# A change to a kernel

A Trainium2 kernel in Tile for eight cores. Each change is traced through the code before it is run; then its result is given, and at the end why.

## The inputs

From the reference program:

~~~python
D_MODEL = 1024
BATCH = 1
SEQ = 512
DEPTH = 1
DEC_BATCH = 1
DEC_SEQ = 1024
PAST_LEN = 128
N_FOURIER_GROUPS = 4
FOURIER_GROUP_DIM = 128
FOURIER_WIDTH = N_FOURIER_GROUPS * FOURIER_GROUP_DIM
N_RET_HEADS = 8
RET_QK_DIM = 64
RET_V_DIM = 128
RET_QK_WIDTH = N_RET_HEADS * RET_QK_DIM
RET_V_WIDTH = N_RET_HEADS * RET_V_DIM
CHUNK = 128
ROPE_THETA = 10000.0
D_FF = 2816
CONV_WIDTH = 3
NORM_EPS = 1e-6
GN_EPS = 1e-5
IN_SPLITS = [FOURIER_WIDTH, RET_QK_WIDTH, RET_QK_WIDTH, RET_V_WIDTH, RET_V_WIDTH, D_MODEL, D_MODEL]
IN_WIDTH = sum(IN_SPLITS)
kernel_name = "hybrid_fnet_retention_convglu_encoder"
_drawn_inputs = setup_float32
def setup_float32(seed: int = 0) -> dict:
    key = jax.random.key(0)
    ks = jax.random.split(key, 16)
    f32 = jnp.float32
    gamma0 = 1.0 - 2.0 ** (-5.0 - np.arange(N_RET_HEADS, dtype=np.float32))
    logit0 = jnp.asarray(np.log(gamma0 / (1.0 - gamma0)).astype(np.float32))
    decay_logit = logit0[None, None, :] + 0.05 * jax.random.normal(ks[7], (DEPTH, 2, N_RET_HEADS), f32)
    return {
        "x_prompt": jax.random.normal(ks[0], (BATCH, SEQ, D_MODEL), f32),
        "x_sample": jax.random.normal(ks[1], (DEC_BATCH, DEC_SEQ, D_MODEL), f32),
        "norm1_g": 1.0 + 0.02 * jax.random.normal(ks[2], (DEPTH, D_MODEL), f32),
        "w_in": jax.random.normal(ks[3], (DEPTH, D_MODEL, IN_WIDTH), f32) * D_MODEL ** -0.5,
        "w_four_proj": jax.random.normal(ks[4], (DEPTH, FOURIER_WIDTH, D_MODEL), f32) * FOURIER_WIDTH ** -0.5,
        "w_ret_proj": jax.random.normal(ks[5], (DEPTH, RET_V_WIDTH, D_MODEL), f32) * RET_V_WIDTH ** -0.5,
        "w_out": jax.random.normal(ks[6], (DEPTH, D_MODEL, D_MODEL), f32) * D_MODEL ** -0.5,
        "ret_decay_logit": decay_logit,
        "norm2_g": 1.0 + 0.02 * jax.random.normal(ks[8], (DEPTH, D_MODEL), f32),
        "w_up": jax.random.normal(ks[9], (DEPTH, D_MODEL, 2 * D_FF), f32) * D_MODEL ** -0.5,
        "conv_w": jax.random.normal(ks[10], (DEPTH, CONV_WIDTH, D_FF), f32) * CONV_WIDTH ** -0.5,
        "conv_b": 0.01 * jax.random.normal(ks[11], (DEPTH, D_FF), f32),
        "w_down": jax.random.normal(ks[12], (DEPTH, D_FF, D_MODEL), f32) * D_FF ** -0.5,
        "final_norm_g": 1.0 + 0.02 * jax.random.normal(ks[13], (D_MODEL,), f32),
    }
def setup_float32(seed=0):
    import zlib
    import numpy as np
    out = dict(_drawn_inputs(seed))
    spreads = {}
    factors = {'norm1_g': 3.409, 'norm2_g': 4.077, 'conv_b': 23.395, 'final_norm_g': 7.509}
    for name, (base, spread) in spreads.items():
        noise = np.random.default_rng([zlib.crc32(name.encode()), seed]).standard_normal(out[name].shape)
        drawn = base * np.exp(spread * noise) if base else spread * noise
        out[name] = __import__('jax').numpy.asarray(drawn.astype(out[name].dtype))
    for name, factor in factors.items():
        out[name] = (out[name] * factor).astype(out[name].dtype)
    return out
def setup_inputs():
    return {k: jnp.asarray(v).astype(jnp.bfloat16) for k, v in setup_float32(0).items()}
~~~

## The kernel

This version passes the check below. Parts that the changes do not touch are left out, as marked.

~~~python
import math
import ml_dtypes
import numpy as np
import concourse.bass as bass
import concourse.tile as tile
from concourse import mybir
from concourse.libnrt import (
    PhysicalAddress,
    get_dma_mask_from_physical,
    logical_to_physical_core_id,
)
BF = mybir.dt.bfloat16
F32 = mybir.dt.float32
I32 = mybir.dt.int32
AF = mybir.ActivationFunctionType
OP = mybir.AluOpType
AX = mybir.AxisListType
NCOL = 1542
# ... lines 19 to 22 left out
def _tables():
# ... lines 24 to 26 left out
    c, s = np.cos(ang), np.sin(ang)
    cq, sq = c / 8, s / 8
    rope = np.concatenate([cq, cq, c, c, -sq, sq, -s, s], axis=1)
    t["rope"] = rope.reshape(8, 128, 256).transpose(1, 0, 2).astype(ml_dtypes.bfloat16)
    def seq(n):
        a = 2 * np.pi * ((np.arange(n)[:, None] * np.arange(n)[None, :]) % n) / n
        k = n // 128
        tab = np.stack([np.cos(a), -np.sin(a)], 0).reshape(2, k, 128, n)
        return tab.transpose(2, 0, 1, 3).astype(ml_dtypes.bfloat16)
    t["fs"] = seq(512)
    t["fp"] = seq(256)
    p1 = 2 * np.pi * np.arange(512) / 1024
    p2 = 2 * np.pi * np.arange(256) / 512
    tw = np.concatenate(
        [np.cos(p1).reshape(4, 128), np.cos(p2).reshape(2, 128), np.sin(p1).reshape(4, 128), np.sin(p2).reshape(2, 128)], 0
    )
    t["tw"] = tw.T.astype(np.float32)
    a = 2 * np.pi * ((np.arange(128)[:, None] * np.arange(128)[None, :]) % 128) / 128
    cc, ss = np.cos(a) / math.sqrt(128), np.sin(a) / math.sqrt(128)
    t["ch"] = np.concatenate(
        [cc[:, :64], ss[:, :64], cc[:, 64:], ss[:, 64:]], 1
    ).astype(ml_dtypes.bfloat16)
# ... lines 49 to 56 stand in the diff
    taken = 0
    out = {}
    order = sorted(range(8), key=lambda r: bin(get_dma_mask_from_physical(src_phys, dst_phys[r])).count("1"))
    for r in order:
        free = get_dma_mask_from_physical(src_phys, dst_phys[r]) & ~taken
        es = [e for e in range(16) if free >> e & 1][:2]
        assert len(es) == 2
        m = sum(1 << e for e in es)
# ... lines 65 to 67 left out
def kernel(tc: tile.TileContext, ins: dict, outs: list) -> None:
    nc = tc.nc
    tabs = {k: nc.inline_tensor(v, name="tab_" + k) for k, v in _tables().items()}
    x_p, x_s = ins["x_prompt"], ins["x_sample"]
    w_in = ins["w_in"]
    pid = nc.partition_id()
# ... lines 74 to 76 left out
    ):
        A1, A2, BB, CC = 0, 49408, 49408 + 90112, 49408 + 90112 + 49152
        cnt = [0]
        def at(off, shape, dt, name):
            return big.tile(shape, dt, name=name, offset=off)
        class Bump:
            def __init__(self, off, end):
                self.off, self.end = off, end
            def __call__(self, shape, dt, name):
                n = int(np.prod(shape[1:])) * mybir.dt.size(dt)
                n = (n + 31) // 32 * 32
                t = at(self.off, shape, dt, name)
                self.off += n
                assert self.off <= self.end, (name, self.off, self.end)
                return t
        def mm(shape=(128, 512)):
            cnt[0] += 1
            return ps.tile(list(shape), F32, name=f"mm{cnt[0]}", tag="mm", bufs=5)
        def tr():
            cnt[0] += 1
            return ps.tile([128, 8, 128], BF, name=f"tr{cnt[0]}", tag="tr", bufs=3)
        c = Bump(CC, CC + 24128)
        ident = c([128, 128], BF, "ident")
        ones = c([128, 128], BF, "ones")
        vecs = c([128, 128], F32, "vecs")
        xo = c([128, 8, 196], BF, "xo")
        uo = c([128, 8, 196], BF, "uo")
        sgr = c([128, 8, 196], BF, "sgr")
        ta = c([128, 8, 196], BF, "ta")
# ... lines 106 to 113 stand in the diff
        o_raw = a.off
        wf = a([128, 8, 128], BF, "wf")
        wqk = a([128, 8, 128], BF, "wqk")
        wv = a([128, 8, 128], BF, "wv")
        qq = at(o_raw, [128, 12, 128], BF, "qq")
        zk = at(o_raw + 3072, [128, 12, 128], BF, "zk")
# ... lines 120 to 148 stand in the diff
        rbuf = a([128, NCOL], BF, "rbuf")
        wg = [at(BB + 8192 * i, [128, 8, 512], BF, f"wg{i}") for i in range(6)]
        wfour = at(A1 + 24672, [128, 4, 1024], BF, "wfour")
        wret = at(A1 + 24672 + 8192, [128, 8, 1024], BF, "wret")
        wout = at(A1, [128, 8, 1024], BF, "wout")
        sc = nc.scalar
        sy = nc.sync
# ... lines 156 to 197 stand in the diff
            y0 = ti.bitcast(F32)
            src = y0
            for _ in range(2):
                ve.tensor_tensor(out=t, in0=src, in1=src, op=OP.mult)
# ... lines 202 to 262 stand in the diff
            for k in range(8):
                pe.transpose(p[:, k, :], xt[t][:, 128 * k : 128 * (k + 1)], ident[:])
            sc.activation(out=sqs[:], in_=xt[t][:], func=AF.Square, accum_out=ssq[:, t : t + 1])
            ve.tensor_copy(out=xT[:, :, coff[t] : coff[t] + 128], in_=p[:])
        def rst(lo, hi):
# ... lines 268 to 274 stand in the diff
                pe.matmul(
                    p[:, 0:384], lhsT=xT[:, k, coff[t] : coff[t] + 128], rhs=wall[:, k, :], start=k == 0, stop=k == 7
                )
            sc.activation(out=proj[:, t, :], in_=p[:, 0:384], func=AF.Copy, scale=rstd[:, t : t + 1])
        rcnt = [0]
        def ropes(t0, c0):
            a_, b_ = rtmp[2 * (rcnt[0] % 2)], rtmp[2 * (rcnt[0] % 2) + 1]
            rcnt[0] += 1
            src = proj[:, t0 : t0 + 4, 128:256]
            ve.tensor_tensor(out=a_[:], in0=src, in1=rope[:, c0 : c0 + 4, 0:128], op=OP.mult)
            s5 = proj[:, t0 : t0 + 4, 128:256].rearrange("p t (a h d) -> p t a h d", a=2, h=2)
            r5 = rope[:, c0 : c0 + 4, 128:256].rearrange("p t (a h d) -> p t a h d", a=2, h=2)
            b5 = b_[:].rearrange("p t (a h d) -> p t a h d", a=2, h=2)
# ... lines 288 to 299 stand in the diff
            p = tr()
            for i in range(4):
# ... lines 302 to 316 stand in the diff
            )
        def ret_states(t0, n):
            kvs = []
            for g in range(n // 4):
                p = mm()
                for i in range(4):
                    t = t0 + 4 * g + i
                    pe.matmul(p[:, 128 * i : 128 * (i + 1)], lhsT=kfb[:, t, :], rhs=proj[:, t, 256:384], start=True, stop=True)
                kvs.append(p)
            def kv(i, lo):
                return kvs[i // 4][lo : lo + 64, 128 * (i % 4) : 128 * (i % 4 + 1)]
            for i in range(n - 1):
                ve.scalar_tensor_tensor(
                    out=S[0:64, t0 + i + 1, :], in0=S[0:64, t0 + i, :], scalar=g128[0:64], in1=kv(i, 0), op0=OP.mult, op1=OP.add
                )
                b = n - 1 - i
                ve.scalar_tensor_tensor(
                    out=S[64:128, t0 + b - 1, :], in0=S[64:128, t0 + b, :], scalar=g128[64:128], in1=kv(b, 64),
                    op0=OP.mult, op1=OP.add,
                )
            sc.activation(out=Sb[:, t0 : t0 + n, :], in_=S[:, t0 : t0 + n, :], func=AF.Copy)
        ocnt = [0]
        def ret_out(t0):
            u = ocnt[0] % 2
            ocnt[0] += 1
            o = mm()
            for i in range(4):
                t = t0 + i
                sl = o[:, 128 * i : 128 * (i + 1)]
                pe.matmul(sl, lhsT=sT[:, t, :], rhs=proj[:, t, 256:384], start=True, stop=False)
# ... lines 347 to 363 stand in the diff
            f0 = proj[:, t0 : t0 + h, 0:128]
            f1 = proj[:, t0 + h : t0 + n, 0:128]
            lc, ls = lhsC[:, l0 : l0 + h, :], lhsS[:, l0 : l0 + h, :]
            ve.tensor_tensor(out=lc[:, :, 0:64], in0=f0[:, :, 0:64], in1=f1[:, :, 0:64], op=OP.add)
            ve.tensor_tensor(out=ls[:, :, 0:64], in0=f0[:, :, 64:128], in1=f1[:, :, 64:128], op=OP.add)
            o, m1, m2 = (ftm[:, i, 0:h, :] for i in range(3))
            gp.tensor_tensor(out=o, in0=f0, in1=f1, op=OP.subtract)
            ve.tensor_tensor(out=m1, in0=o, in1=tw[:, l0 : l0 + h].unsqueeze(2).to_broadcast([128, h, 128]), op=OP.mult)
            ve.tensor_tensor(out=m2, in0=o, in1=tw[:, 6 + l0 : 6 + l0 + h].unsqueeze(2).to_broadcast([128, h, 128]), op=OP.mult)
            ve.tensor_tensor(out=lc[:, :, 64:128], in0=m1[:, :, 0:64], in1=m2[:, :, 64:128], op=OP.subtract)
            ve.tensor_tensor(out=ls[:, :, 64:128], in0=m2[:, :, 0:64], in1=m1[:, :, 64:128], op=OP.add)
            p = mm()
            N = 64 * n
            for k in range(h):
                pe.matmul(p[:, 0:N], lhsT=lc[:, k, :], rhs=tab[:, 0, k, :], start=k == 0, stop=False)
                pe.matmul(p[:, 0:N], lhsT=ls[:, k, :], rhs=tab[:, 1, k, :], start=False, stop=k == h - 1)
            yv = ybuf[:, s0 : s0 + 2 * N].rearrange("p (m two) -> p m two", two=2)
# ... lines 381 to 412 stand in the diff
            for arm in tc.SwitchCoreId([mybir.EngineType.Pool], n=256):
                h = arm.logical % 8
                base = arm.logical - h
                phys = [logical_to_physical_core_id(base + r, node_id_4=arm.node_id_4, trn_type="TRN2") for r in range(8)]
                masks = _a2a_masks(arm.pa.phys, phys)
                trs = []
                for r in range(8):
                    pa = PhysicalAddress.from_phys(phys[r])
                    def dst(ap):
                        return bass.Dst(ap, rid=pa.rid, pnc=pa.pnc, write_sem=cc.sems[0].sem)
                    hp = 64 * (h % 2)
                    ps0, ss0 = PB - 1 + 64 * r, SB - 1 + 128 * r
                    trs.append(
                        bass.RemoteDMATransfer(
                            dma_engine_mask=masks[r],
                            pieces=[
                                ([ybuf[:, ps0 : ps0 + 66]], [dst(yrecv[hp : hp + 64, h // 2, 0:66])]),
                                ([ybuf[:, ss0 : ss0 + 130]], [dst(yrecv[hp : hp + 64, h // 2, 66:196])]),
                                ([rbuf[:, ps0 : ps0 + 66]], [dst(rrecv[:, h, 0:66])]),
                                ([rbuf[:, ss0 : ss0 + 130]], [dst(rrecv[:, h, 66:196])]),
                            ],
                            alu_op=bass.HOSTGEN_ALU_COPY,
                        )
# ... lines 436 to 459 stand in the diff
                mt = m + e
                for k in range(8):
                    pe.matmul(
                        p[:, 196 * e : 196 * (e + 1)], lhsT=wg[mt // 4][:, k, 128 * (mt % 4) : 128 * (mt % 4 + 1)],
                        rhs=uo[:, k, :], start=k == 0, stop=k == 7,
                    )
            dst_t = (sgr, ta, tb)[m // 8]
            j = m % 8
            p3 = p[:, 0:392].rearrange("p (e n) -> p e n", e=2)
            sc.activation(out=dst_t[:, j : j + 2, :], in_=p3, func=AF.Tanh, scale=0.5)
            if m < 8:
# ... lines 471 to 481 stand in the diff
                pe.matmul(p[:, 0:196], lhsT=wfour[:, k, 128 * m : 128 * (m + 1)], rhs=yrecv[:, k, :], start=k == 0, stop=k == 3)
            for k in range(8):
                pe.matmul(p[:, 196:392], lhsT=wret[:, k, 128 * m : 128 * (m + 1)], rhs=rrecv[:, k, :], start=k == 0, stop=k == 7)
            ve.scalar_tensor_tensor(out=ta[:, m, :], in0=ta[:, m, :], scalar=1.0, in1=p[:, 0:196], op0=OP.add, op1=OP.mult)
# ... lines 486 to 503 stand in the diff
            g = at(A2 + 8192 * i, [128, 8, 256], BF, f"wug{i}")
            v = at(A2 + 8192 * i + 4096, [128, 8, 256], BF, f"wuv{i}")
            sy.dma_start(out=g[:], in_=wu_k[:, :, 256 * i : 256 * (i + 1)])
            sy.dma_start(out=v[:], in_=wu_k[:, :, 2816 + 256 * i : 2816 + 256 * (i + 1)])
            wu.append((g, v))
        wd = []
        wd_k = ins["w_down"][0].rearrange("(k p) n -> p k n", p=128)
        for i in range(11):
            d = at(A1 + 4096 * i, [128, 2, 1024], BF, f"wd{i}")
# ... lines 513 to 532 stand in the diff
            for k in range(8):
# ... lines 534 to 599 stand in the diff
~~~

## The check

Each version is built for the chip and then run in the instruction-level simulator with its race detector on. The run must end, and the outputs must be finite and agree with the reference within bounds. A version can fail by a data race, a semaphore race, a deadlock, NaN or inf, wrong values, a read of memory that it has not written, or a refusal by the build. The simulator fills memory that was never written with NaN and refuses most reads of bytes that still belong to an earlier tile. Tile gives a tile its slot at its first write; tiles of one tag take their slots in the order in which the code first writes them, while other ready work may be reordered; a deadlock over slots is found when the kernel is built. The race detector takes semaphore waits and drains, with what follows from them, as order. Queue order serves between TensorE's matmuls and transposes, except in the row-tile case below; on another engine it does not order a compute instruction's write after an earlier compute instruction's read, whatever the distance. It also counts as data races, when nothing orders them, two engines on one PSUM bank and 32-partition quadrant, reads included; two matmuls from different row tiles of one tiling mode into one bank and quadrant; and two Pool instructions in which different Q7 cores both read or both write the same 16 partitions, the cores being counted from each operand's start partition. A wait on an engine's compute instruction covers its earlier compute instructions. Most reads of SBUF or PSUM bytes last written under another tensor's name are refused, padding included.

## Change 1, to the kernel above

~~~diff
--- before.py
+++ after.py
@@ -49,8 +49,9 @@
     j = np.arange(128)[:, None].astype(np.float64)
     i = np.arange(128)[None, :].astype(np.float64)
     eq = np.where(j < 64, i + 1, 128 - i)
-    pos = np.concatenate([eq, np.maximum(i - j, 0), np.maximum(j - i, 0), 127 - j, j], 1)
+    pos = np.concatenate([eq, np.maximum(i - j, 0), np.maximum(j - i, 0), 127 - j, j, t.pop("tw")], 1)
     t["pos"] = pos.astype(np.float32)
+    t["pair"] = (np.equal.outer(np.arange(128) % 64, np.arange(128) % 64) / 1024).astype(np.float32)
     t["id"] = np.eye(128).astype(ml_dtypes.bfloat16)
     return t
 def _a2a_masks(src_phys, dst_phys):
@@ -106,8 +107,10 @@
         tb = c([128, 8, 196], BF, "tb")
         yrecv = c([128, 4, 196], BF, "yrecv")
         rrecv = c([128, 8, 196], BF, "rrecv")
-        fing = c([128, 1024], BF, "fing")
-        small = c([128, 64], F32, "small")
+        fing = c([128, 512], BF, "fing")
+        small = c([128, 128], F32, "small")
+        pair = c([128, 128], F32, "pair")
+        lgb = c([128, 2], BF, "lgb")
         xT = at(A1, [128, 8, NCOL], BF, "xT")
         xt = [at(A1 + 24672 + 2048 * i, [128, 1024], BF, f"xt{i}") for i in range(12)]
         a = Bump(A2, A2 + 90112)
@@ -120,29 +123,32 @@
         o_t = a.off
         wfT = a([128, 8, 128], BF, "wfT")
         vrows = a([128, 128], BF, "vrows")
+        vrows1 = a([128, 128], BF, "vrows1")
         chn = a([128, 128], BF, "chn")
         kfb = a([128, 12, 128], BF, "kfb")
         wall = a([128, 8, 384], BF, "wall")
         fsT = a([128, 2, 4, 512], BF, "fsT")
         fpT = a([128, 2, 2, 256], BF, "fpT")
-        tw = a([128, 12], F32, "tw")
         lhsC = a([128, 6, 128], BF, "lhsC")
         lhsS = a([128, 6, 128], BF, "lhsS")
         ftm = a([128, 3, 4, 128], BF, "ftm")
         rope = a([128, 8, 256], BF, "rope")
         rtmp = [a([128, 4, 128], BF, f"rtmp{i}") for i in range(4)]
-        pos = a([128, 386], F32, "pos")
+        pos = a([128, 398], F32, "pos")
+        tw = pos[:, 386:398]
+        own_r = a([128, 3, 196], F32, "own_r")
+        own_i = a([128, 196], F32, "own_i")
+        dtm = a([128, 128], F32, "dtm")
         qdec = a([128, 128], BF, "qdec")
         dmat = a([128, 128], BF, "dmat")
         proj = a([128, 12, 384], BF, "proj")
-        qqT = a([128, 12, 128], BF, "qqT")
-        zkT = a([128, 12, 128], BF, "zkT")
+        qkT = a([128, 3, 8, 128], BF, "qkT")
         qfbT = a([128, 12, 128], BF, "qfbT")
         sT = a([128, 12, 128], BF, "sT")
         S = a([128, 12, 128], F32, "S")
         Sb = a([128, 12, 128], BF, "Sb")
         o_osq = a.off
-        osq = [a([128, 4, 128], F32, f"osq{i}") for i in range(2)]
+        osq = [a([128, 4, 128], BF, f"osq{i}") for i in range(2)]
         sqs = at(o_osq, [128, 1024], BF, "sqs")
         rtok = [a([128, 4, 128], BF, f"rtok{i}") for i in range(2)]
         ybuf = a([64, NCOL], BF, "ybuf")
@@ -156,42 +162,45 @@
         ve = nc.vector
         gp = nc.gpsimd
         pe = nc.tensor
-        sy.dma_start(out=ident[:], in_=tabs["id"][:, :])
-        for i in range(8):
-            sy.dma_start(out=xt[i][:], in_=x_s[0, 128 * i : 128 * (i + 1), :])
-        for i in range(4):
-            sy.dma_start(out=xt[8 + i][:], in_=x_p[0, 128 * i : 128 * (i + 1), :])
-        ve.memset(vrows[:], 0.0)
-        sc.dma_start(out=vrows[0:8, :], in_=ins["norm1_g"][0].rearrange("(k p) -> k p", p=128))
-        sc.dma_start(out=vrows[8:16, :], in_=ins["norm2_g"][0].rearrange("(k p) -> k p", p=128))
-        sc.dma_start(out=vrows[16:82, :], in_=ins["conv_w"][0].flatten().rearrange("(k p) -> k p", p=128))
-        sc.dma_start(out=vrows[82:104, :], in_=ins["conv_b"][0].rearrange("(k p) -> k p", p=128))
-        w_k = w_in[0].rearrange("(k p) n -> p k n", p=128)
-        sc.dma_start(out=wf[:], in_=w_k[:, :, bass.ds((pid // 2) * 128, 128)])
-        sc.dma_start(out=wqk[:, :, 0:64], in_=w_k[:, :, bass.ds(pid * 64 + 512, 64)])
-        sc.dma_start(out=wqk[:, :, 64:128], in_=w_k[:, :, bass.ds(pid * 64 + 1024, 64)])
-        sc.dma_start(out=wv[:], in_=w_k[:, :, bass.ds(pid * 128 + 1536, 128)])
-        sc.dma_start(out=chn[:], in_=tabs["ch"][:, bass.ds((pid % 2) * 128, 128)])
-        lgx = small[:, 0:2]
-        lgb = at(CC + 24064, [128, 2], BF, "lgb")
-        sc.dma_start(out=lgb[:], in_=ins["ret_decay_logit"][0].rearrange("a b -> b a").to_broadcast([128, 2]))
-        sc.dma_start(out=pos[:], in_=tabs["pos"][:, :])
-        sc.dma_start(out=rope[:], in_=tabs["rope"][:, :, :])
-        sc.dma_start(out=tw[:], in_=tabs["tw"][:, :])
-        sc.dma_start(out=fsT[:], in_=tabs["fs"][:, :, :, :])
-        sc.dma_start(out=fpT[:], in_=tabs["fp"][:, :, :, :])
-        sc.dma_start(out=fing[:], in_=ins["final_norm_g"].rearrange("(o n) -> o n", o=1).to_broadcast([128, 1024]))
-        ve.memset(ones[:], 1.0)
-        gp.memset(zk[:], 0.0)
         gp.memset(S[:], 0.0)
         for lo, hi in ((0, 2), (514, 516), (1540, 1542)):
             gp.memset(xT[:, :, lo:hi], 0.0)
             gp.memset(ybuf[:, lo:hi], 0.0)
             gp.memset(rbuf[:, lo:hi], 0.0)
-        for i in range(6):
+        w_k = w_in[0].rearrange("(k p) n -> p k n", p=128)
+        ve.memset(vrows1[:], 0.0)
+        ve.memset(ones[:], 1.0)
+        ve.memset(vrows[:], 0.0)
+        sc.dma_start(out=vrows1[0:8, :], in_=ins["norm1_g"][0].rearrange("(k p) -> k p", p=128))
+        sc.dma_start(out=lgb[:], in_=ins["ret_decay_logit"][0].rearrange("a b -> b a").to_broadcast([128, 2]))
+        sc.dma_start(out=wf[:], in_=w_k[:, :, bass.ds((pid // 2) * 128, 128)])
+        sc.dma_start(out=wqk[:, :, 0:64], in_=w_k[:, :, bass.ds(pid * 64 + 512, 64)])
+        sc.dma_start(out=wqk[:, :, 64:128], in_=w_k[:, :, bass.ds(pid * 64 + 1024, 64)])
+        sc.dma_start(out=wv[:], in_=w_k[:, :, bass.ds(pid * 128 + 1536, 128)])
+        sy.dma_start(out=ident[:], in_=tabs["id"][:, :])
+        for i in range(3):
+            sy.dma_start(out=xt[i][:], in_=x_s[0, 128 * i : 128 * (i + 1), :])
+        sy.dma_start(out=chn[:], in_=tabs["ch"][:, bass.ds((pid % 2) * 128, 128)])
+        for i in range(3, 5):
+            sy.dma_start(out=xt[i][:], in_=x_s[0, 128 * i : 128 * (i + 1), :])
+        sy.dma_start(out=pos[:], in_=tabs["pos"][:, :])
+        for i in range(5, 8):
+            sy.dma_start(out=xt[i][:], in_=x_s[0, 128 * i : 128 * (i + 1), :])
+        sy.dma_start(out=rope[:], in_=tabs["rope"][:, :, :])
+        for i in range(4):
+            sy.dma_start(out=xt[8 + i][:], in_=x_p[0, 128 * i : 128 * (i + 1), :])
+        sy.dma_start(out=wg[0][:], in_=w_k[:, :, 2560:3072])
+        sy.dma_start(out=fsT[:], in_=tabs["fs"][:, :, :, :])
+        sy.dma_start(out=wg[1][:], in_=w_k[:, :, 3072:3584])
+        sy.dma_start(out=fpT[:], in_=tabs["fp"][:, :, :, :])
+        sy.dma_start(out=vrows[8:16, :], in_=ins["norm2_g"][0].rearrange("(k p) -> k p", p=128))
+        sy.dma_start(out=vrows[16:82, :], in_=ins["conv_w"][0].flatten().rearrange("(k p) -> k p", p=128))
+        sy.dma_start(out=vrows[82:104, :], in_=ins["conv_b"][0].rearrange("(k p) -> k p", p=128))
+        for i in range(2, 6):
             sy.dma_start(out=wg[i][:], in_=w_k[:, :, 2560 + 512 * i : 2560 + 512 * (i + 1)])
         sy.dma_start(out=wfour[:], in_=ins["w_four_proj"][0].rearrange("(k p) n -> p k n", p=128))
         sy.dma_start(out=wret[:], in_=ins["w_ret_proj"][0].rearrange("(k p) n -> p k n", p=128))
+        sy.dma_start(out=wout[:], in_=ins["w_out"][0].rearrange("(k p) n -> p k n", p=128))
         ncount = [0]
         def newton(y, v, t, ti):
             ve.tensor_scalar(out=ti, in0=v.bitcast(I32), scalar1=-0.5, scalar2=float(0x5F3759DF), op0=OP.mult, op1=OP.add)
@@ -202,61 +211,71 @@
                 ve.scalar_tensor_tensor(out=t, in0=t, scalar=-0.5, in1=v, op0=OP.mult, op1=OP.mult)
                 ve.scalar_tensor_tensor(out=y, in0=t, scalar=1.5, in1=src, op0=OP.add, op1=OP.mult)
                 src = y
-        vp = tr()
-        pe.transpose(vp[:, 0, :], vrows[:], ident[:])
-        ve.tensor_copy(out=vecs[:], in_=vp[:, 0, :])
-        g1 = vecs[:, 0:8]
+        g1 = vecs[:, 104:112]
         g2 = vecs[:, 8:16]
+        lgx = small[:, 0:2]
+        lab = small[:, 2:4]
+        lg = small[:, 4:6]
+        lgq = small[:, 6:7]
+        kd = small[:, 7:9]
+        g128 = small[:, 9:10]
         ve.tensor_copy(out=lgx, in_=lgb[:])
-        lab = small[:, 2:4]
         ve.tensor_scalar(out=lab, in0=lgx, scalar1=-1.0, scalar2=None, op0=OP.mult)
         ve.tensor_tensor(out=lab, in0=lab, in1=lgx, op=OP.min)
         sc.activation(out=lab, in_=lab, func=AF.Exp)
         sc.activation(out=lab, in_=lab, func=AF.Ln, bias=1.0)
-        lg = small[:, 4:6]
         ve.scalar_tensor_tensor(out=lg, in0=lgx, scalar=0.0, in1=lab, op0=OP.min, op1=OP.subtract)
-        lgq = small[:, 6:7]
         ve.tensor_copy(out=lgq[0:64], in_=lg[0:64, 0:1])
         ve.tensor_copy(out=lgq[64:128], in_=lg[64:128, 1:2])
-        dtm = at(o_osq + 2048, [128, 128], F32, "dtm")
-        sc.activation(out=qdec[:], in_=pos[:, 0:128], func=AF.Exp, scale=lgq)
-        ve.tensor_scalar(out=dtm[:], in0=pos[:, 128:256], scalar1=lg[:, 0:1], scalar2=None, op0=OP.mult)
-        ve.scalar_tensor_tensor(out=dtm[:], in0=pos[:, 256:384], scalar=lg[:, 1:2], in1=dtm[:], op0=OP.mult, op1=OP.add)
-        sc.activation(out=dmat[:], in_=dtm[:], func=AF.Exp)
-        kd = small[:, 7:9]
-        sc.activation(out=kd[:, 0:1], in_=pos[:, 384:385], func=AF.Exp, scale=lg[:, 0:1])
-        sc.activation(out=kd[:, 1:2], in_=pos[:, 385:386], func=AF.Exp, scale=lg[:, 1:2])
-        g128 = small[:, 9:10]
         sc.activation(out=g128, in_=lgq, func=AF.Exp, scale=128.0)
-        wp = tr()
-        for k in range(8):
-            pe.transpose(wp[:, k, :], wf[:, k, :], ident[:])
-        ve.tensor_copy(out=wfT[:], in_=wp[:])
-        for half in range(2):
-            wm = mm()
-            for k in range(4):
-                pe.matmul(wm[:, 128 * k : 128 * (k + 1)], lhsT=wfT[:, 4 * half + k, :], rhs=chn[:], start=True, stop=True)
-            ve.tensor_tensor(
-                out=wall[:, 4 * half : 4 * half + 4, 0:128],
-                in0=wm[:].rearrange("p (k n) -> p k n", k=4),
-                in1=g1[:, 4 * half : 4 * half + 4].unsqueeze(2).to_broadcast([128, 4, 128]),
-                op=OP.mult,
+        def decay():
+            sc.activation(out=qdec[:], in_=pos[:, 0:128], func=AF.Exp, scale=lgq)
+            ve.tensor_scalar(out=dtm[:], in0=pos[:, 128:256], scalar1=lg[:, 0:1], scalar2=None, op0=OP.mult)
+            ve.scalar_tensor_tensor(
+                out=dtm[:], in0=pos[:, 256:384], scalar=lg[:, 1:2], in1=dtm[:], op0=OP.mult, op1=OP.add
             )
-        ve.tensor_tensor(
-            out=wall[:, :, 128:256], in0=wqk[:], in1=g1.unsqueeze(2).to_broadcast([128, 8, 128]), op=OP.mult
-        )
+            sc.activation(out=dmat[:], in_=dtm[:], func=AF.Exp)
+            sc.activation(out=kd[:, 0:1], in_=pos[:, 384:385], func=AF.Exp, scale=lg[:, 0:1])
+            sc.activation(out=kd[:, 1:2], in_=pos[:, 385:386], func=AF.Exp, scale=lg[:, 1:2])
         vmean = small[:, 16:24]
-        ve.tensor_reduce(out=vmean, in_=wv[:], axis=AX.X, op=OP.add)
-        ve.tensor_scalar(out=vmean, in0=vmean, scalar1=1.0 / 128, scalar2=None, op0=OP.mult)
-        for k in range(8):
-            ve.tensor_scalar(
-                out=wall[:, k, 256:384], in0=wv[:, k, :], scalar1=vmean[:, k : k + 1], scalar2=g1[:, k : k + 1],
-                op0=OP.subtract, op1=OP.mult,
-            )
+        def wall_prep():
+            vp = tr()
+            pe.transpose(vp[:, 0, :], vrows1[:], ident[:])
+            ve.tensor_copy(out=g1, in_=vp[:, 0, 0:8])
+            wp = tr()
+            for k in range(8):
+                pe.transpose(wp[:, k, :], wf[:, k, :], ident[:])
+            ve.tensor_copy(out=wfT[:], in_=wp[:])
+            for half in range(2):
+                wm = mm()
+                for k in range(4):
+                    pe.matmul(
+                        wm[:, 128 * k : 128 * (k + 1)], lhsT=wfT[:, 4 * half + k, :], rhs=chn[:], start=True, stop=True
+                    )
+                ve.tensor_tensor(
+                    out=wall[:, 4 * half : 4 * half + 4, 0:128],
+                    in0=wm[:].rearrange("p (k n) -> p k n", k=4),
+                    in1=g1[:, 4 * half : 4 * half + 4].unsqueeze(2).to_broadcast([128, 4, 128]),
+                    op=OP.mult,
+                )
+            for k in range(8):
+                ve.tensor_scalar(
+                    out=wall[:, k, 128:256], in0=wqk[:, k, :], scalar1=g1[:, k : k + 1], scalar2=None, op0=OP.mult
+                )
+            ve.tensor_reduce(out=vmean, in_=wv[:], axis=AX.X, op=OP.add)
+            ve.tensor_scalar(out=vmean, in0=vmean, scalar1=1.0 / 128, scalar2=None, op0=OP.mult)
+            for k in range(8):
+                ve.tensor_scalar(
+                    out=wall[:, k, 256:384], in0=wv[:, k, :], scalar1=vmean[:, k : k + 1], scalar2=g1[:, k : k + 1],
+                    op0=OP.subtract, op1=OP.mult,
+                )
+        def vecs_prep():
+            vp = tr()
+            pe.transpose(vp[:, 0, :], vrows[:], ident[:])
+            ve.tensor_copy(out=vecs[:, 0:104], in_=vp[:, 0, 0:104])
         ssq = small[:, 24:36]
         rstd = small[:, 36:48]
-        nt = small[:, 48:52]
-        nti = small[:, 52:56]
+        scr = iter(range(56, 128, 4))
         coff = [SB + 128 * i for i in range(8)] + [PB + 128 * i for i in range(4)]
         def xpose(t):
             p = tr()
@@ -268,7 +287,8 @@
             ve.tensor_scalar(
                 out=ssq[:, lo:hi], in0=ssq[:, lo:hi], scalar1=1.0 / 1024, scalar2=1e-6, op0=OP.mult, op1=OP.add
             )
-            newton(rstd[:, lo:hi], ssq[:, lo:hi], nt[:, 0 : hi - lo], nti[:, 0 : hi - lo].bitcast(I32))
+            q0, q1 = next(scr), next(scr)
+            newton(rstd[:, lo:hi], ssq[:, lo:hi], small[:, q0 : q0 + 4], small[:, q1 : q1 + 4].bitcast(I32))
         def project(t):
             p = mm()
             for k in range(8):
@@ -288,12 +308,12 @@
             for h in range(2):
                 ve.tensor_tensor(out=b5[:, :, :, h, :], in0=s5[:, :, :, 1 - h, :], in1=r5[:, :, :, h, :], op=OP.mult)
             ve.tensor_tensor(out=qq[:, t0 : t0 + 4, 0:64], in0=a_[:, :, 0:64], in1=b_[:, :, 0:64], op=OP.add)
-            ve.tensor_copy(out=qq[:, t0 : t0 + 4, 64:128], in_=qq[:, t0 : t0 + 4, 0:64])
+            ve.tensor_tensor(out=qq[:, t0 : t0 + 4, 64:128], in0=a_[:, :, 0:64], in1=b_[:, :, 0:64], op=OP.add)
             ve.tensor_tensor(out=zk[:, t0 : t0 + 4, 64:128], in0=a_[:, :, 64:128], in1=b_[:, :, 64:128], op=OP.add)
-            ve.tensor_scalar(
+            gp.tensor_scalar(
                 out=kfb[:, t0 : t0 + 4, 0:64], in0=zk[:, t0 : t0 + 4, 64:128], scalar1=kd[:, 0:1], scalar2=None, op0=OP.mult
             )
-            ve.tensor_scalar(
+            gp.tensor_scalar(
                 out=kfb[:, t0 : t0 + 4, 64:128], in0=zk[:, t0 : t0 + 4, 64:128], scalar1=kd[:, 1:2], scalar2=None, op0=OP.mult
             )
         def ret_scores(t0):
@@ -302,15 +322,15 @@
                 pe.transpose(p[:, i, :], qq[:, t0 + i, :], ident[:])
             for i in range(4):
                 pe.transpose(p[:, 4 + i, :], zk[:, t0 + i, :], ident[:])
-            sc.activation(out=qqT[:, t0 : t0 + 4, :], in_=p[:, 0:4, :], func=AF.Copy)
-            sc.activation(out=zkT[:, t0 : t0 + 4, :], in_=p[:, 4:8, :], func=AF.Copy)
+            g = t0 // 4
+            sc.activation(out=qkT[:, g, :, :], in_=p[:], func=AF.Copy)
             ve.tensor_tensor(
-                out=qfbT[:, t0 : t0 + 4, :], in0=qqT[:, t0 : t0 + 4, :],
+                out=qfbT[:, t0 : t0 + 4, :], in0=qkT[:, g, 0:4, :],
                 in1=qdec[:].unsqueeze(1).to_broadcast([128, 4, 128]), op=OP.mult,
             )
             s = mm()
             for i in range(4):
-                pe.matmul(s[:, 128 * i : 128 * (i + 1)], lhsT=zkT[:, t0 + i, :], rhs=qqT[:, t0 + i, :], start=True, stop=True)
+                pe.matmul(s[:, 128 * i : 128 * (i + 1)], lhsT=qkT[:, g, 4 + i, :], rhs=qkT[:, g, i, :], start=True, stop=True)
             ve.tensor_tensor(
                 out=sT[:, t0 : t0 + 4, :], in0=s[:].rearrange("p (t n) -> p t n", t=4),
                 in1=dmat[:].unsqueeze(1).to_broadcast([128, 4, 128]), op=OP.mult,
@@ -347,17 +367,17 @@
                 pe.matmul(sl, lhsT=qfbT[:, t, :], rhs=Sb[:, t, :], start=False, stop=True)
             o3 = o[:].rearrange("p (t n) -> p t n", t=4)
             sc.activation(out=osq[u][:], in_=o3, func=AF.Square)
-            v = small[:, 56:60]
+            qs = [next(scr) for _ in range(4)]
+            v, r, n0, n1 = (small[:, q : q + 4] for q in qs)
             ve.tensor_reduce(out=v, in_=osq[u][:], axis=AX.X, op=OP.add)
             ve.tensor_scalar(out=v, in0=v, scalar1=1.0 / 128, scalar2=1e-5, op0=OP.mult, op1=OP.add)
-            r = small[:, 60:64]
-            newton(r, v, nt[:], nti[:].bitcast(I32))
+            newton(r, v, n0, n1.bitcast(I32))
             ve.tensor_tensor(out=rtok[u][:], in0=o3, in1=r.unsqueeze(2).to_broadcast([128, 4, 128]), op=OP.mult)
             p = tr()
             for i in range(4):
                 pe.transpose(p[:, i, :], rtok[u][:, i, :], ident[:])
             sc.activation(
-                out=rbuf[:, coff[t0] : coff[t0] + 512], in_=p[:, 0:4, :].rearrange("p t n -> p (t n)"), func=AF.Copy
+                out=rbuf[:, coff[t0] : coff[t0] + 512], in_=p[:, 0:4, :].rearrange("p t n -> p (t n)"), func=AF.Copy, scale=0.5
             )
         def fourier(t0, n, tab, l0, s0):
             h = n // 2
@@ -381,32 +401,53 @@
             scale = 1.0 / math.sqrt(2 * N)
             sc.activation(out=yv[:, :, 0], in_=p[0:64, 0:N], func=AF.Copy, scale=scale)
             ve.tensor_scalar(out=yv[:, :, 1], in0=p[64:128, 0:N], scalar1=scale, scalar2=None, op0=OP.mult)
-        for t in range(4):
+        xosq = tb
+        def rsq_cols(v_ps):
+            v, t, y = own_r[:, 0, :], own_r[:, 1, :], own_r[:, 2, :]
+            ve.tensor_scalar(out=v, in0=v_ps, scalar1=1.0 / 1024, scalar2=1e-6, op0=OP.mult, op1=OP.add)
+            newton(y, v, t, own_i[:].bitcast(I32))
+            return y
+        def own_uo():
+            gp.tensor_tensor(out=xosq[:], in0=xo[:], in1=xo[:], op=OP.mult)
+            vo = mm()
+            for k in range(8):
+                pe.matmul(vo[:, 0:196], lhsT=ones[:], rhs=xosq[:, k, :], start=k == 0, stop=k == 7)
+            ro = rsq_cols(vo[:, 0:196])
+            gp.tensor_tensor(out=uo[:], in0=xo[:], in1=g1.unsqueeze(2).to_broadcast([128, 8, 196]), op=OP.mult)
+            gp.tensor_tensor(out=uo[:], in0=uo[:], in1=ro.unsqueeze(1).to_broadcast([128, 8, 196]), op=OP.mult)
+        for t in range(2):
+            xpose(t)
+        wall_prep()
+        for t in range(2, 4):
             xpose(t)
         rst(0, 4)
+        gp.memset(zk[:, :, 0:64], 0.0)
         for t in range(4, 8):
             xpose(t)
             project(t - 4)
         rst(4, 8)
+        decay()
         ropes(0, 0)
-        ret_scores(0)
         for t in range(8, 12):
             xpose(t)
             project(t - 4)
         rst(8, 12)
         ve.tensor_copy(out=xo[:, :, 0:66], in_=xT[:, :, bass.ds(pid * 64 + PB - 1, 66)])
         ve.tensor_copy(out=xo[:, :, 66:196], in_=xT[:, :, bass.ds(pid * 128 + SB - 1, 130)])
+        ret_scores(0)
         ropes(4, 4)
-        ret_states(0, 8)
-        ret_scores(4)
         for t in range(8, 12):
             project(t)
+        ret_scores(4)
+        ret_states(0, 8)
+        ropes(8, 0)
         fourier(0, 8, fsT, 0, SB)
+        ret_scores(8)
+        ret_states(8, 4)
+        vecs_prep()
+        own_uo()
         ret_out(0)
         ret_out(4)
-        ropes(8, 0)
-        ret_states(8, 4)
-        ret_scores(8)
         fourier(8, 4, fpT, 4, PB)
         ret_out(8)
         with tc.collective(replica_groups=[list(range(8))], shared_outs=[yrecv[:], rrecv[:]], sems=1) as cc:
@@ -436,24 +477,6 @@
                     )
                 cc.remote_dma_fused(trs)
             cc.wait_inc(cc.sems[0], 16, acquire=[yrecv[:], rrecv[:]])
-        xsq = at(BB, [128, 8, 196], BF, "xsq")
-        own_r = at(o_osq, [128, 3, 196], F32, "own_r")
-        def rsq_cols(v_ps):
-            v, t, y = own_r[:, 0, :], own_r[:, 1, :], own_r[:, 2, :]
-            ve.tensor_scalar(out=v, in0=v_ps, scalar1=1.0 / 1024, scalar2=1e-6, op0=OP.mult, op1=OP.add)
-            ti = own_i[:].bitcast(I32)
-            newton(y, v, t, ti)
-            return y
-        own_i = at(o_osq + 2368, [128, 196], F32, "own_i")
-        o_own2 = A2 + 90112
-        xosq = at(o_t, [128, 8, 196], BF, "xosq")
-        gp.tensor_tensor(out=xosq[:], in0=xo[:], in1=xo[:], op=OP.mult)
-        vo = mm()
-        for k in range(8):
-            pe.matmul(vo[:, 0:196], lhsT=ones[:], rhs=xosq[:, k, :], start=k == 0, stop=k == 7)
-        ro = rsq_cols(vo[:, 0:196])
-        for k in range(8):
-            ve.scalar_tensor_tensor(out=uo[:, k, :], in0=xo[:, k, :], scalar=g1[:, k : k + 1], in1=ro, op0=OP.mult, op1=OP.mult)
         for m in range(0, 24, 2):
             p = mm()
             for e in range(2):
@@ -471,11 +494,8 @@
                 ve.scalar_tensor_tensor(
                     out=sgr[:, j : j + 2, :], in0=sgr[:, j : j + 2, :], scalar=1.0, in1=p3, op0=OP.add, op1=OP.mult
                 )
-        sy.dma_start(out=wout[:], in_=ins["w_out"][0].rearrange("(k p) n -> p k n", p=128))
-        for k in range(8):
-            ve.scalar_tensor_tensor(
-                out=rrecv[:, k, :], in0=rrecv[:, k, :], scalar=0.5, in1=sgr[:, k, :], op0=OP.mult, op1=OP.mult
-            )
+        for k in range(0, 8, 4):
+            ve.tensor_tensor(out=rrecv[:, k : k + 4, :], in0=rrecv[:, k : k + 4, :], in1=sgr[:, k : k + 4, :], op=OP.mult)
         for m in range(8):
             p = mm()
             for k in range(4):
@@ -486,18 +506,13 @@
             ve.scalar_tensor_tensor(out=tb[:, m, :], in0=tb[:, m, :], scalar=1.0, in1=p[:, 196:392], op0=OP.add, op1=OP.mult)
             gp.tensor_tensor(out=ta[:, m, :], in0=ta[:, m, :], in1=tb[:, m, :], op=OP.add)
         x2 = xo
-        vn = mm()
         for m in range(8):
             p = mm()
             for k in range(8):
                 pe.matmul(p[:, 0:196], lhsT=wout[:, k, 128 * m : 128 * (m + 1)], rhs=ta[:, k, :], start=k == 0, stop=k == 7)
             ve.scalar_tensor_tensor(out=x2[:, m, :], in0=p[:, 0:196], scalar=0.5, in1=xo[:, m, :], op0=OP.mult, op1=OP.add)
-            gp.tensor_tensor(out=tb[:, m, :], in0=x2[:, m, :], in1=x2[:, m, :], op=OP.mult)
-        for m in range(8):
-            pe.matmul(vn[:, 0:196], lhsT=ones[:], rhs=tb[:, m, :], start=m == 0, stop=m == 7)
-        r2 = rsq_cols(vn[:, 0:196])
-        for k in range(8):
-            ve.scalar_tensor_tensor(out=uo[:, k, :], in0=x2[:, k, :], scalar=g2[:, k : k + 1], in1=r2, op0=OP.mult, op1=OP.mult)
+            sc.activation(out=uo[:, m, :], in_=x2[:, m, :], func=AF.Copy, scale=g2[:, m : m + 1])
+            sc.activation(out=tb[:, m, :], in_=x2[:, m, :], func=AF.Square)
         wu = []
         wu_k = ins["w_up"][0].rearrange("(k p) n -> p k n", p=128)
         for i in range(11):
@@ -513,20 +528,24 @@
             wd.append(d)
         for i in (6, 7, 8, 9, 10, 0, 1, 2, 3, 4, 5):
             sy.dma_start(out=wd[i][:], in_=wd_k[:, 2 * i : 2 * i + 2, :])
-        b = Bump(BB + 3200, BB + 49152)
+        fg = ins["final_norm_g"].rearrange("(h n) -> h n", h=2)
+        for h in range(2):
+            sy.dma_start(out=fing[64 * h : 64 * h + 64, :], in_=fg[h : h + 1, :].to_broadcast([64, 512]))
+        sy.dma_start(out=pair[:], in_=tabs["pair"][:, :])
+        b = Bump(BB, BB + 49152)
         hT = b([128, 22, 194], BF, "hT")
-        recvS = b([128, 8, 1024], BF, "recvS")
-        recvP = b([128, 4, 1024], BF, "recvP")
-        outS = b([128, 1024], BF, "outS")
-        outP = b([64, 1024], BF, "outP")
+        recv = [b([128, 8, 512], BF, f"recv{i}") for i in range(3)]
+        outb = [b([128, 512], BF, f"outb{i}") for i in range(3)]
         fsq = b([128, 512], BF, "fsq")
         hgs = [b([128, 196], BF, f"hg{i}") for i in range(3)]
         hcs = [b([128, 194], BF, f"hc{i}") for i in range(3)]
         ges = [b([128, 194], BF, f"ge{i}") for i in range(3)]
-        fsm = b([128, 16], F32, "fsm")
-        gp.memset(recvS[:], 0.0)
-        gp.memset(recvP[:], 0.0)
-        for i in range(22):
+        fsm = b([128, 32], F32, "fsm")
+        r2s = b([128, 3, 196], F32, "r2s")
+        r2i = b([128, 196], F32, "r2i")
+        r2b = b([128, 196], BF, "r2b")
+        r2 = r2s[:, 2, :]
+        def up_mm(i):
             g, v = wu[i // 2]
             cs = slice(128 * (i % 2), 128 * (i % 2) + 128)
             p = mm()
@@ -534,66 +553,79 @@
                 pe.matmul(p[:, 0:196], lhsT=g[:, k, cs], rhs=uo[:, k, :], start=k == 0, stop=k == 7)
             for k in range(8):
                 pe.matmul(p[:, 196:392], lhsT=v[:, k, cs], rhs=uo[:, k, :], start=k == 0, stop=k == 7)
+            return p
+        def up_post(i, p):
             hg, hc, ge = hgs[i % 3], hcs[i % 3], ges[i % 3]
             def cw(j):
                 return vecs[:, 16 + 22 * j + i : 17 + 22 * j + i]
-            sc.activation(out=hg[:], in_=p[:, 0:196], func=AF.Copy)
-            ve.tensor_scalar(out=hc[:], in0=hg[:, 0:194], scalar1=cw(0), scalar2=None, op0=OP.mult)
-            ve.scalar_tensor_tensor(out=hc[:], in0=hg[:, 1:195], scalar=cw(1), in1=hc[:], op0=OP.mult, op1=OP.add)
+            ve.tensor_tensor(out=hg[:], in0=p[:, 0:196], in1=r2, op=OP.mult)
+            sc.activation(out=hc[:], in_=hg[:, 1:195], func=AF.Identity, scale=cw(1), bias=vecs[:, 82 + i : 83 + i])
+            ve.scalar_tensor_tensor(out=hc[:], in0=hg[:, 0:194], scalar=cw(0), in1=hc[:], op0=OP.mult, op1=OP.add)
             ve.scalar_tensor_tensor(out=hc[:], in0=hg[:, 2:196], scalar=cw(2), in1=hc[:], op0=OP.mult, op1=OP.add)
-            sc.activation(out=ge[:], in_=hc[:], func=AF.Gelu, bias=vecs[:, 82 + i : 83 + i])
+            sc.activation(out=ge[:], in_=hc[:], func=AF.Gelu)
+            gp.tensor_tensor(out=ge[:], in0=ge[:], in1=r2b[:, 1:195], op=OP.mult)
             ve.tensor_tensor(out=hT[:, i, :], in0=ge[:], in1=p[:, 197:391], op=OP.mult)
-        def down(rows, hsl, xsl, dst, fs0):
-            pp = []
-            for hf in range(2):
-                p = mm()
-                for i in range(22):
+        p0 = up_mm(0)
+        vn = mm()
+        for m in range(8):
+            pe.matmul(vn[:, 0:196], lhsT=ones[:], rhs=tb[:, m, :], start=m == 0, stop=m == 7)
+        ve.tensor_scalar(out=r2s[:, 0, :], in0=vn[:, 0:196], scalar1=1.0 / 1024, scalar2=1e-6, op0=OP.mult, op1=OP.add)
+        newton(r2, r2s[:, 0, :], r2s[:, 1, :], r2i[:].bitcast(I32))
+        ve.tensor_copy(out=r2b[:], in_=r2)
+        up_post(0, p0)
+        for i in range(1, 22):
+            up_post(i, up_mm(i))
+        def down(bi, h0):
+            p = mm()
+            ob = outb[bi]
+            for m in range(4):
+                for hf in range(2):
                     pe.matmul(
-                        p[0:rows, :], lhsT=hT[:, i, hsl], rhs=wd[i // 2][:, i % 2, 512 * hf : 512 * (hf + 1)],
-                        start=i == 0, stop=False,
+                        p[64 * hf : 64 * hf + 64, 128 * m : 128 * (m + 1)], lhsT=x2[:, 4 * hf + m, h0 + 1 : h0 + 65],
+                        rhs=ident[:], start=m == 0, stop=False,
                     )
-                for m in range(4):
+            for i in range(22):
+                for hf in range(2):
                     pe.matmul(
-                        p[0:rows, 128 * m : 128 * (m + 1)], lhsT=x2[:, 4 * hf + m, xsl], rhs=ident[:], start=False, stop=m == 3
+                        p[64 * hf : 64 * hf + 64, :], lhsT=hT[:, i, h0 : h0 + 64],
+                        rhs=wd[i // 2][:, i % 2, 512 * hf : 512 * (hf + 1)], start=False, stop=i == 21,
                     )
-                sc.activation(out=fsq[0:rows, :], in_=p[0:rows, :], func=AF.Square, accum_out=fsm[0:rows, fs0 + hf : fs0 + hf + 1])
-                pp.append(p)
-            v = fsm[0:rows, fs0 + 2 : fs0 + 3]
-            ve.tensor_tensor(out=v, in0=fsm[0:rows, fs0 : fs0 + 1], in1=fsm[0:rows, fs0 + 1 : fs0 + 2], op=OP.add)
-            ve.tensor_scalar(out=v, in0=v, scalar1=1.0 / 1024, scalar2=1e-6, op0=OP.mult, op1=OP.add)
-            y = fsm[0:rows, fs0 + 3 : fs0 + 4]
-            newton(y, v, fsm[0:rows, fs0 + 4 : fs0 + 5], fsm[0:rows, fs0 + 5 : fs0 + 6].bitcast(I32))
-            for hf in range(2):
-                cs = slice(512 * hf, 512 * (hf + 1))
-                ve.scalar_tensor_tensor(
-                    out=dst[0:rows, cs], in0=pp[hf][0:rows, :], scalar=y, in1=fing[0:rows, cs], op0=OP.mult, op1=OP.mult
-                )
-        down(64, slice(0, 64), slice(1, 65), outP, 0)
-        down(128, slice(66, 194), slice(67, 195), outS, 8)
-        with tc.collective(
-            replica_groups=[list(range(8))], shared_outs=[recvS[:], recvP[:]], sems=1, alternate_barrier_sems=True
-        ) as cc:
-            for arm in tc.SwitchCoreId([mybir.EngineType.Pool], n=256):
-                r = arm.logical % 8
-                base = arm.logical - r
-                phys = [logical_to_physical_core_id(base + q, node_id_4=arm.node_id_4, trn_type="TRN2") for q in range(8)]
-                pa = PhysicalAddress.from_phys(phys[0])
-                def dst(ap):
-                    return bass.Dst(ap, rid=pa.rid, pnc=pa.pnc, write_sem=cc.sems[0].sem)
-                cc.remote_dma_fused(
-                    [
-                        bass.RemoteDMATransfer(
-                            dma_engine_mask=get_dma_mask_from_physical(arm.pa.phys, phys[0]),
-                            pieces=[
-                                ([outP[:]], [dst(recvP[64 * (r % 2) : 64 * (r % 2) + 64, r // 2, :])]),
-                                ([outS[:]], [dst(recvS[:, r, :])]),
-                            ],
-                            alu_op=bass.HOSTGEN_ALU_COPY,
-                        )
+            f = [fsm[:, 8 * bi + q : 8 * bi + q + 1] for q in range(6)]
+            sc.activation(out=fsq[:], in_=p[:], func=AF.Square, accum_out=f[0])
+            q = mm()
+            pe.matmul(q[:, 0:1], lhsT=pair[:], rhs=f[0], start=True, stop=True)
+            ve.tensor_scalar(out=f[1], in0=q[:, 0:1], scalar1=1e-6, scalar2=None, op0=OP.add)
+            newton(f[2], f[1], f[3], f[4].bitcast(I32))
+            ve.scalar_tensor_tensor(out=ob[:], in0=p[:], scalar=f[2], in1=fing[:], op0=OP.mult, op1=OP.mult)
+            rv = recv[bi]
+            with tc.collective(
+                replica_groups=[list(range(8))], shared_outs=[rv[:]], sems=1, alternate_barrier_sems=True
+            ) as cc:
+                for arm in tc.SwitchCoreId([mybir.EngineType.Pool], n=256):
+                    r = arm.logical % 8
+                    base = arm.logical - r
+                    phys = [
+                        logical_to_physical_core_id(base + q, node_id_4=arm.node_id_4, trn_type="TRN2") for q in range(8)
                     ]
-                )
-                if r == 0:
-                    tot = sum(bin(get_dma_mask_from_physical(q, phys[0])).count("1") for q in phys)
-                    cc.wait_inc(cc.sems[0], tot, acquire=[recvS[:], recvP[:]])
-        sy.dma_start(out=outs[0][0].rearrange("(j p) n -> p j n", p=128), in_=recvP[:])
-        sc.dma_start(out=outs[1][0].rearrange("(j p) n -> p j n", p=128), in_=recvS[:])
+                    pa = PhysicalAddress.from_phys(phys[0])
+                    d = bass.Dst(rv[:, r, :], rid=pa.rid, pnc=pa.pnc, write_sem=cc.sems[0].sem)
+                    cc.remote_dma_fused(
+                        [
+                            bass.RemoteDMATransfer(
+                                dma_engine_mask=get_dma_mask_from_physical(arm.pa.phys, phys[0]),
+                                srcs=[ob[:]], dsts=[d], alu_op=bass.HOSTGEN_ALU_COPY,
+                            )
+                        ]
+                    )
+                    if r == 0:
+                        tot = sum(bin(get_dma_mask_from_physical(q, phys[0])).count("1") for q in phys)
+                        cc.wait_inc(cc.sems[0], tot, acquire=[rv[:]])
+            if bi == 0:
+                ov = outs[0][0].rearrange("(r t) (h c) -> h t r c", t=64, h=2)
+            else:
+                ov = outs[1][0].rearrange("(r e t) (h c) -> e h t r c", t=64, e=2, h=2)[bi - 1]
+            for h, eng in ((0, sy), (1, sc)):
+                eng.dma_start(out=ov[h], in_=rv[64 * h : 64 * h + 64, :, :])
+        down(0, 0)
+        down(1, 66)
+        down(2, 130)
~~~

### Trace

1. Hunks in order.
 - Tables: `tw` is folded into `pos` (398 columns); `pair` is added.
 - Constants: `fing` is halved; `small` goes to 128 columns; `pair` and `lgb` join the Bump.
 - A2: `vrows1` and `qkT` are new; `own_r`, `own_i` and `dtm` join the Bump; `osq` becomes BF.
 - Loads: reordered over `sy`/`sc`; the `wout` load is moved early; the memset of `zk` leaves this block.
 - Prep: wrapped in functions; `g1` moves to `vecs[:, 104:112]`; the Newton scratch comes from `scr`.
 - Ropes and scores: two `kfb` multiplies go to `gp`; `qqT`/`zkT` merge into `qkT`.
 - `ret_out`: new scratch, and scale 0.5 on `rbuf`.
 - Schedule: the `own_uo`, `ret_scores` and `fourier` calls move.
 - After the exchange: the factor 0.5 goes; `uo` becomes x2*g2 without r2.
 - FFN: `recv[0..2]` and `outb[0..2]` replace `recvS`/`recvP`/`outS`/`outP`; the two memsets of the receive tiles go; r2 is applied after the up matmul.
 - `down`: three calls, three collectives with `sems=1`, output DMAs inside.

2. Constants space. ident 256 + ones 256 + vecs 512 = 1024; five tiles of 3136 = 15680; yrecv 1568, rrecv 3136; fing 1024, small 512, pair 512, lgb 32. The total is 23488, limit 24128. It fits.

3. A2 space. wf/wqk/wv 6144; wfT 2048; vrows, vrows1, chn 768; kfb 3072; wall 6144; fsT 8192; fpT 2048; lhsC/lhsS 3072; ftm 3072; rope 4096; rtmp 4096; pos 1600; own_r 2368; own_i 800; dtm 512; qdec/dmat 512; proj 9216; qkT 6144; qfbT 3072; sT 3072; S 6144; Sb 3072; osq 2048; rtok 2048; ybuf and rbuf 6208. The sum is 89568 of 90112, so 544 bytes remain and the assert holds.

4. BB space. hT 8544, recv 24576 (ends at 33120), outb 3072, fsq 1024, hgs/hcs/ges 3744, fsm 128, r2s 2368, r2i 800, r2b 416. The total is 44672 of 49152. `recv[0]` starts at BB + 8544, inside `wg[1]`; `recv[2]` ends inside `wg[4]`. All of these bytes were written by the `wg` loads on every core.

5. Does the scratch iterator run out? `range(56, 128, 4)` gives 18 values. Three `rst` calls take 2 each, three `ret_out` calls take 4 each: 6 + 12 = 18. The last one is column 124, ending at 128. Exact fit.

6. Tables. `pos` has 128*3 + 2 + 12 = 398 columns, and `tw` is `pos[:, 386:398]`, cos in 0:6 and sin in 6:12. `fourier` indexes `6 + l0`. Right. `g1` comes from rows 0:8 of `vrows1`; `vecs_prep` writes columns 0:104 and cannot overwrite 104:112. Rows 8:104 of `vrows` hold norm2, conv_w and conv_b, all read after `vecs_prep`.

7. Can the early `wout` load overwrite `xT`, or deadlock? `wout` sits at A1 over `xT`. `xT` is first written by `gp.memset(xT[:, :, lo:hi], 0.0)`, earlier in the code, so the slot of `wout` waits for the last reader of `xT`. These readers need `xt`, `wall` and `ident`, whose loads stand ahead of `wout` on `sy`. Only `wu` and later loads sit behind. No cycle.

8. `zk` overlaps `wqk` and `wv`. Its memset of `[:, :, 0:64]` now follows `wall_prep`, the last reader of both. Columns 64:128 are written by `ropes` before the transposes read them. `kd` is written in `decay()` before the `gp` multiplies. All operands of the new `gp` instructions (`kfb`, `uo`, `ge`) are SBUF, so the PSUM ban does not bite.

9. FFN arithmetic. `up_mm` yields unnormalised gates; `hg = p * r2` restores the norm per column, `ge` takes r2b, and the value half is multiplied once. Identity adds the conv bias before Gelu, as the old bias did. The 0.5 on `rbuf` replaces the 0.5 on `rrecv`. `p0` and `vn` take two of five `mm` slots, and `vn` needs only `tb`. Values agree.

10. PSUM in `down`. For hf=0 the matmul with m=0 starts on partitions 0:64, clearing the bank's bits in quadrants 0 and 1; m=1..3 find clear bits and overwrite. For hf=1 the region is quadrants 2 and 3. The Trainium skill (PSUM page) gives the zero region as the whole 2 KiB bank times the written quadrants, so the two halves are independent. i=0..21 then add everywhere. These are column tiles of one row tile, so no row-tile collision arises.
   `pair` holds 1/1024 where p%64 matches, so `q` is the mean over both halves. Slices for `h0` = 0, 66, 130 use x2 columns 1:65, 67:131, 131:195. The output rearranges also match.

11. Who writes `recv[bi]` before it is read? The writers are the eight remote transfers, whose destination is `bass.Dst(rv[:, r, :], rid=pa.rid, pnc=pa.pnc, ...)` with `PhysicalAddress.from_phys(phys[0])`. Every core sends to core 0 only. For r=0, 3 and 7 the slots are `rv[:, 0, :]`, `rv[:, 3, :]` and `rv[:, 7, :]`, all in core 0's SBUF. Core 0 gets 8 x 512 columns on 128 partitions, complete, and its wait with `acquire=[rv[:]]` precedes the read.

12. Do cores 1 to 7 read it? The wait stands under `if r == 0:`, but the reads are outside the arm and unconditional:
   `eng.dma_start(out=ov[h], in_=rv[64 * h : 64 * h + 64, :, :])`.
   So core 3 also reads 64 x 8 x 512 elements of its own `recv[0]` on `sy` and again on `sc`. No printed instruction writes them there: the removed `gp.memset(recvS[:], 0.0)` and `gp.memset(recvP[:], 0.0)` were the only local writers of the old receive tiles, and no memset of `recv[i]` replaces them.

13. Might `shared_outs=[rv[:]]` count as a write? It may give the tile its slot and order the remote writes, but it stores no data on core 3. By step 4 the last writer of the bytes from BB + 8544 there is the DMA load of `wg[1]`, under another name. The first exchange is different: there `rrecv` is a destination on all eight cores, as `masks[r]` and `phys[r]` run over r. The suspicion therefore stands, and follows on every schedule for bi=0.

14. Remaining places. The `sc` output DMA can hold the ScalarE queue of core 0 until its peers send; the peers' own arms carry no receive wait, so no printed cycle appears. How barrier semaphores alternate over three collectives in a row is not in the printed lines; no finding rests on it.

15. Weighing. Space, scratch, PSUM bits and arithmetic close. The certain fault is the unconditional store from `recv[0]` on cores 1 to 7, whose bytes still belong to `wg` since the memsets went. It should appear as a refused read at the first output DMA, before any comparison of values. The one doubt is whether the collective's declaration of shared outputs satisfies the memory check on the other cores.

Verdict before the run: it reads memory that it has not written, or goes out of bounds (chance of passing: 17 in 100).

### Result

The version read memory that it had not written, or went out of bounds.

~~~text
concourse.bass_interp.WorkerFailure: Worker process crashed during simulation: 2 (exit code 1), 5 (exit code 1), 7 (exit code 1), 8 (exit code 1)
Worker 2 raised RuntimeError: Attempt to read data for sbuf tensor recv0_1591 (id: 116) accessed memory that's potentially conflicting with
- wg1_175 (line 82, id: 74)
- wg2_176 (line 82, id: 75)
~~~

## Trying a fix

Steps 12 and 13 found it. The message names `recv0`, whose 8192 bytes from BB + 8544 end at BB + 16736, hence both `wg1` and `wg2`. The removed memsets set it off. `recv[1]` and `recv[2]` share the slip; every core must write all three tiles locally.

~~~diff
--- before.py
+++ after.py
@@ -546,4 +546,6 @@
         r2b = b([128, 196], BF, "r2b")
         r2 = r2s[:, 2, :]
+        for i in range(3):
+            gp.memset(recv[i][:], 0.0)
         def up_mm(i):
             g, v = wu[i // 2]
~~~

The three memsets give every byte of `recv[0]` to `recv[2]` an owner on all eight cores, so the unconditional stores read zeros on cores 1 to 7. On core 0 the memsets stand before each collective that lists the tile in `shared_outs`, as the old ones did, and space is unchanged. The new writes wait only for readers of `wg`. The remaining risk is the three collectives in a row with alternating barrier semaphores, which the first fault may have hidden. Chance of passing: 77 in 100.

The patched version passed the check.

The pass confirms that the missing local write was the fault; it was a simulator run, not a chip run. The patch cures it for all three tiles and keeps the split receive. On cores 1 to 7 the stores now carry zeros, as they did before the change. The check accepted that; the gathered result is on core 0 alone. "every core must write all three tiles locally" is too strong: core 0 receives every byte, and putting the output DMAs under `if r == 0:` would be another place to mend, not run. The printed `tc.SwitchCoreId` lists Pool alone, while those DMAs are issued on `sy` and `sc`, so this would take more than moving the lines.

## Why change 1 failed

The rule, from the check's text, is that most reads of SBUF or PSUM bytes last written under another tensor's name are refused, and a DMA's read of its source here was one of them. Before the change, the memsets of `recvS` and `recvP` wrote the receive bytes under their own names on every core, ahead of the unconditional stores.

On a chip the old bytes would simply be stored into the outputs of cores 1 to 7; core 0 receives everything and waits through `acquire=[rv[:]]`.

The trace in hindsight. The trace's verdict was right, and steps 11 to 13 decided it. The result settles step 13's doubt: declaring `shared_outs` did not count as a write on the other cores.

Step 13 is incomplete rather than wrong in naming `wg[1]`: the last 352 bytes of `recv[0]` lie in `wg[2]`.

Step 7 is false where it says of `xt`, `wall` and `ident` that their loads stand ahead of `wout` on `sy`: of the inputs of `wall` only `chn` and `ident` load there, while `wf`, `wqk`, `wv` and `vrows1` load on `sc`. Those loads stand at the head of `sc`, before anything that needs `wout`, so its conclusion of no cycle holds.

Step 14 left the barrier semaphores open; the patched version ran the three collectives in a row and the check reported nothing.

To carry over. When a receive tile loses its memset in a gather to one core, check which cores execute the later read and what each of them last wrote in those bytes under that tile's name.
